# A change to a kernel

A Trainium2 kernel in raw Bass. Each change is traced through the code before it is run; then its result is given, and at the end why.

## The inputs

From the reference program:

~~~python
D_MODEL = 1024
BATCH = 1
SEQ = 128
DEPTH = 1
DEC_BATCH = 1
DEC_SEQ = 128
PAST_LEN = 128
GRID_W = 64
D_S5 = 768
S5_H = 16
N_S5_GROUPS = D_S5 // S5_H
S5_STATE = 64
D_FNET = D_MODEL - D_S5
N_FNET_GROUPS = 4
FNET_GW = D_FNET // N_FNET_GROUPS
N_EXPERTS = 32
TOP_K = 4
D_FF = D_MODEL
SWIGLU_LIMIT = 7.0
SWIGLU_ALPHA = 1.702
RMS_EPS = 1e-6
DT_MIN = 1e-3
DT_MAX = 1e-1
POS_TEMP = 10000.0
kernel_name = 'hymba_s5_fnet_moe_diffusion_step'
_drawn_inputs = setup_inputs
def setup_inputs(seed: int = 0) -> dict:
    key = jax.random.key(seed)
    ks = jax.random.split(key, 32)
    f32 = jnp.float32
    def nrm(k, shape, scale):
        return scale * jax.random.normal(k, shape, f32)
    G, P, H, E, D = N_S5_GROUPS, S5_STATE, S5_H, N_EXPERTS, D_MODEL
    lam_im = jnp.broadcast_to(jnp.pi * jnp.arange(P, dtype=f32), (DEPTH, 2, G, P)) + nrm(ks[7], (DEPTH, 2, G, P), 0.01)
    return {
        'x_prompt': nrm(ks[0], (BATCH, SEQ, D), 1.0),
        'x_sample': nrm(ks[1], (DEC_BATCH, DEC_SEQ, D), 1.0),
        'c': nrm(ks[2], (DEC_BATCH, D), 1.0),
        'state_s5_re': nrm(ks[3], (DEC_BATCH, DEPTH, 2, G, P), 0.3),
        'state_s5_im': nrm(ks[4], (DEC_BATCH, DEPTH, 2, G, P), 0.3),
        'c_ctx': nrm(ks[5], (D,), 1.0),
        'w_ada': nrm(ks[6], (DEPTH, D, 6 * D), D ** -0.5),
        'b_ada': nrm(ks[8], (DEPTH, 6 * D), 0.01),
        'norm1_g': 1.0 + nrm(ks[9], (DEPTH, D), 0.02),
        'w_in': nrm(ks[10], (DEPTH, D, D), D ** -0.5),
        's5_lam_re': -0.5 + nrm(ks[11], (DEPTH, 2, G, P), 0.01),
        's5_lam_im': lam_im,
        's5_log_dt': jax.random.uniform(ks[12], (DEPTH, 2, G), f32, math.log(DT_MIN), math.log(DT_MAX)),
        's5_b_re': nrm(ks[13], (DEPTH, 2, G, P, H), (2 * H) ** -0.5),
        's5_b_im': nrm(ks[14], (DEPTH, 2, G, P, H), (2 * H) ** -0.5),
        's5_c_re': nrm(ks[15], (DEPTH, 2, G, H, P), (2 * P) ** -0.5),
        's5_c_im': nrm(ks[16], (DEPTH, 2, G, H, P), (2 * P) ** -0.5),
        's5_d': nrm(ks[17], (DEPTH, D_S5), 1.0),
        's5_w_glu': nrm(ks[18], (DEPTH, D_S5, D_S5), D_S5 ** -0.5),
        'w_fnet': nrm(ks[19], (DEPTH, N_FNET_GROUPS, FNET_GW, FNET_GW), FNET_GW ** -0.5),
        'w_out': nrm(ks[20], (DEPTH, D, D), D ** -0.5),
        'norm2_g': 1.0 + nrm(ks[21], (DEPTH, D), 0.02),
        'w_router': nrm(ks[22], (DEPTH, D, E), D ** -0.5),
        'b_router': nrm(ks[23], (DEPTH, E), 0.01),
        'w_gate': nrm(ks[24], (DEPTH, E, D, D_FF), D ** -0.5),
        'b_gate': nrm(ks[25], (DEPTH, E, D_FF), 0.01),
        'w_up': nrm(ks[26], (DEPTH, E, D, D_FF), D ** -0.5),
        'b_up': nrm(ks[27], (DEPTH, E, D_FF), 0.01),
        'w_down': nrm(ks[28], (DEPTH, E, D_FF, D), D_FF ** -0.5),
        'b_down': nrm(ks[29], (DEPTH, E, D), 0.01),
        'norm_f_g': 1.0 + nrm(ks[30], (D,), 0.02),
    }
def setup_inputs(seed=0):
    import zlib
    import numpy as np
    out = dict(_drawn_inputs(seed))
    spreads = {}
    factors = {'s5_lam_re': 3.835,
     'b_router': 3.139,
     'b_gate': 8.0,
     'b_up': 8.0,
     'b_down': 8.0,
     'norm_f_g': 2.764}
    for name, (base, spread) in spreads.items():
        noise = np.random.default_rng([zlib.crc32(name.encode()), seed]).standard_normal(out[name].shape)
        drawn = base * np.exp(spread * noise) if base else spread * noise
        out[name] = __import__('jax').numpy.asarray(drawn.astype(out[name].dtype))
    for name, factor in factors.items():
        out[name] = (out[name] * factor).astype(out[name].dtype)
    return out
~~~

## The kernel

This version passes the check below. Parts that the changes do not touch are left out, as marked.

~~~python
import math
from contextlib import ExitStack
import numpy as np
import concourse.bass as bass
from concourse import mybir
F32 = mybir.dt.float32
BF16 = mybir.dt.bfloat16
I32 = mybir.dt.int32
ALU = mybir.AluOpType
ACT = mybir.ActivationFunctionType
AX = mybir.AxisListType
P = 128
D = 1024
L = 128
KD = D // P
CH = 4
NC = L // CH
G = 48
NP = G // 2
HS = 16
# ... lines 21 to 28 left out
HALF = 512
# ... lines 30 to 120 left out
def build(nc, cst_d, pos_d, x_d, params_d, b_d, c_d, rows_d, skip_d, w_ada, w_in5, w_inf, w_glu, w_out, biases, w_router,
          b_router, w_gate, w_up, w_down, norm_f_g, y_prompt, y_sample, new_re, new_im):
    ctx = ExitStack()
    with ctx:
        BASE = 128 + SCRATCH
        SLOT = 4 * D * 4
        RING = BASE
        A_OFF = RING + 3 * SLOT
        B_OFF = A_OFF + 25344
# ... lines 130 to 135 left out
        F_OFF = RING + NSLOT * SLOT
        def at(name, off, shape, dt=F32):
# ... lines 138 to 149 left out
        KK = at("KK", B_OFF, [P, 5, NP, HS])
# ... lines 151 to 153 left out
        T = at("T", B_OFF + 13824, [P, CH, NP, HS])
# ... lines 155 to 160 left out
        rb = at("rb", RING, [P, 3, D])
        h_mid = at("h_mid", RING + 12288, [P, D])
# ... lines 163 to 180 left out
        h2 = at("h2", F_OFF, [P, 2, D])
# ... lines 182 to 206 left out
        GA = MD + 6 * MODW * 4
# ... lines 208 to 225 left out
        ss = at("ss", GA + 3584 + 192, [P, 8])
# ... lines 227 to 231 left out
        yo = at("yo", RING + SLOT, [P, 2, D])
        sq_end = at("sq_end", RING + SLOT + 8192, [P, D])
        def C(name, rows=slice(None)):
# ... lines 235 to 241 stand in the diff
        def sem(name):
# ... lines 243 to 248 stand in the diff
                  ("zT", 3), ("glu", (2, 3, 4)), ("o", (0, 1, 2)), ("xT0", (5, 6)), ("lg0", (4,)), ("xT1", (5,)),
                  ("o3", (3,)), ("xT2", (6,)), ("lg1", (7,)), ("rk", (5,)), ("cu", (7,)), ("tb", (4,)))
        first, bank_of, turn_of, uses = {}, [], [], [0] * 8
        for n_, k_ in STAGES:
            first[n_] = len(bank_of)
            for i_ in range(k_ if isinstance(k_, int) else len(k_)):
                b_ = len(bank_of) % NB if isinstance(k_, int) else k_[i_]
                bank_of.append(b_)
                turn_of.append(uses[b_])
                uses[b_] += 1
        bank_full = sem("bank_full")
        bank_drained = [sem(f"bank_drained{b}") for b in range(8)]
        def bank(stage, i=0):
            return ps[:, bank_of[first[stage] + i], :]
        def claim(pe, stage, i=0):
            n = first[stage] + i
            if turn_of[n]:
                pe.wait_ge(bank_drained[bank_of[n]], turn_of[n])
            return bank(stage, i)
        def filled(eng, stage, i=0):
            eng.wait_ge(bank_full, first[stage] + i + 1)
            return bank(stage, i)
        def drained(ins, stage, i=0):
            ins.then_inc(bank_drained[bank_of[first[stage] + i]], 1)
        def emptied(eng, stage, i=0):
            n = first[stage] + i
            eng.wait_ge(bank_drained[bank_of[n]], turn_of[n] + 1)
        OUT = [[ps[:, dq, tau * QU:(tau + 1) * QU] for dq in range(4)] for tau in range(2)]
# ... lines 277 to 284 stand in the diff
            seen[h_] += 1
        early_in = [sem(f"early_in{i}") for i in range(4)]
        early_used = [sem(f"early_used{i}") for i in range(4)]
        def early_tile(unit):
            h = early_home[unit]
            return spare if h == SPARE else ring[h]
        def early_wait(eng, unit):
            eng.wait_ge(early_in[early_home[unit]], 16 * (early_turn[unit] + 1))
            return early_tile(unit)
        def mod_bank(j):
            b, col = ((5, 0), (7, 0), (6, 0), (6, 1), (7, 0), (5, 0))[j]
            return ps[:, b, col * MODW:(col + 1) * MODW]
        block = ctx.enter_context(nc.Block())
        def tok_rows(j, s):
            b = (j % 2) * 64 + s * 32
            return slice(b, b + 32), j // 2
        def store_tokens(eng, j):
            for s, t in ((0, y_prompt), (1, y_sample)):
                rows, tau = tok_rows(j, s)
                eng.dma_start(t[0].rearrange("(c j) d -> j c d", j=CH)[j], yo[rows, tau, :]).then_inc(sem("y_out"), 16)
# ... lines 305 to 311 left out
                return r.rearrange("p k c -> p (k c)")
            return r.rearrange("p (q k) c -> p q (k c)", q=2)
        def half_of(w, i):
# ... lines 315 to 320 stand in the diff
                sp.dma_start(dst, src).then_inc(sem(s), 16)
            def early(unit):
                h, turn = early_home[unit], early_turn[unit]
                if turn:
                    sp.wait_ge(early_used[h], turn)
                sp.dma_start(early_tile(unit)[:, :, :].rearrange("p k c -> p (k c)"), w_ada[unit[0], unit[1]])\
                    .then_inc(early_in[h], 16)
            load(PT[:, :], params_d, "params_in")
            load(cst[:, :], cst_d, "cst_in")
            early((1, 0))
            load(x_tok[:, :, :].rearrange("p t d -> p (t d)"), x_d, "x_in")
            early((1, 1))
            load(pos[:, :, :].rearrange("p t d -> p (t d)"), pos_d, "pos_in")
            load(Bt[:, :, :, :].rearrange("p r g h -> p (r g h)"), b_d, "b_in")
            sp.wait_ge(sem("cleared"), 4)
# ... lines 336 to 338 left out
            early((0, 0))
            early((0, 1))
            for h in range(2):
                sp.wait_ge(early_used[h], 1)
                load(w5[:, 4 * h:4 * h + 4, :].rearrange("p k c -> p (k c)"), w_in5[:, 4 * h * DS5:4 * (h + 1) * DS5], f"w5_in{h}")
            load(wfn[:, :, :].rearrange("p k c -> p (k c)"), w_inf, "wfn_in")
            for g2 in range(2):
                r0 = 64 * g2 + 32
                load(skip[r0:r0 + 16, :, :].rearrange("p k h -> p (k h)"), skip_d[g2], "skip_in")
            load(wrt[:, :, :].rearrange("p k e -> p (k e)"), w_router, "route_in")
# ... lines 349 to 367 stand in the diff
            load(wout[:, :, :].rearrange("p k c -> p (k c)"), w_out, "wout_in")
            def prefetch(e, i):
                sp.dma_start(slot(e, i), half_of(W6[i][0][0, e], i)).then_inc(unit_in[e][i], 16)
            sp.wait_ge(sem("mod_sums"), 4)
            sp.wait_ge(sem("gs2_ready"), 1)
# ... lines 373 to 375 left out
            sp.wait_ge(early_used[0], seen[0])
            sp.wait_ge(sem("mods_out"), 16 * 2)
            for b in range(4):
                load(rb[32 * b:32 * b + 32, :, :].rearrange("p n d -> p (n d)"),
                     mods_dram[b % 2:b % 2 + 1, 0:3, :].rearrange("s j d -> s (j d)").broadcast_to([32, 3 * D]), "rb_in")
            sp.wait_ge(bank_full, first["y"] + 3)
            for i in (0, 1, 2):
                prefetch(0, i)
            sp.wait_ge(sem("bias_ready"), 1)
            sp.wait_ge(bank_full, first["zT"] + 3)
            prefetch(0, 3)
            sp.wait_ge(sem("yc_ready"), 3)
# ... lines 388 to 391 left out
            sp.wait_ge(sem("x2_ready"), 2)
            load(x_dram[:, 0:D], x_tok[:, 0, :], "kept")
            sp.wait_ge(bank_full, first["o3"] + 1)
            prefetch(1, 2)
            prefetch(1, 3)
            sp.wait_ge(sem("x2_ready"), 4)
            load(x_dram[:, D:2 * D], x_tok[:, 1, :], "kept")
            sp.wait_ge(sem("kept"), 16 * 2)
            sp.wait_ge(bank_full, first["lg1"] + 1)
            sp.wait_ge(sem("h2_ready"), 4)
# ... lines 402 to 405 left out
            sp.wait_ge(sem("tables"), 1)
            with sp.Fori(1, NE // 2) as pair:
                for turn in range(2):
                    e = 2 * pair + turn
                    done = rounds_before(e - 1)
                    for i in range(UNITS_E):
# ... lines 412 to 418 left out
                        sp.wait_ge(unit_used[i], done)
                        sp.dma_start(slot(turn, i), src).then_inc(unit_in[turn][i], 16)
            done = rounds_before(NE - 1)
            sp.wait_ge(unit_used[0], done)
# ... lines 423 to 426 left out
            sp.wait_ge(sem("y_ready"), 1)
            for j in (0, 1):
                store_tokens(sp, j)
            sp.wait_ge(sem("y_out"), 16 * 8)
        def loc_out(copy, b, i):
            kb, r, g2 = i // 4, i // 2 % 2, i % 2
            at0 = g2 * G + 16 * kb
            return copy(SL[:, 1:NC + 1, r, at0:at0 + 16], b.rearrange("p (c x) -> p c x", x=16))
        def uc_out(copy, b, tau, n, jj):
            return copy(uc[:, 24 * n:24 * n + 24, 2 * tau + jj, :],
                        b[64 * jj:64 * jj + 64, 0:384].rearrange("p (g h) -> p g h", h=HS))
        def zt_out(copy, b, kb):
            return copy(zT[:, 2 * kb:2 * kb + 2, :].rearrange("p g (j x) -> p j g x", j=CH),
                        b.rearrange("p (j g x) -> p j g x", j=CH, g=2))
        def one_stream(a, s):
            return a.rearrange("p (a s c) -> p a s c", s=2, c=NC)[:, :, s, :]
        def state_rows(copy, t, d):
            rows = slice(64 * d, 64 * d + 64)
            chunks = slice(NC - 1 - t, NC - 5 - t if t < NC - 4 else None, -1) if d else slice(t, t + 4)
            return copy(SC[rows, :, :, :, :].rearrange("p r g k (s c) -> p (r g k s) c", c=NC)[:, :, chunks],
                        SL[rows, t:t + 4, :, :].rearrange("p t r x -> p (r x) t"))
        @block.gpsimd
        def _(pool):
            pool.memset(mod[:, :], 0.0).then_inc(sem("cleared"), 1)
# ... lines 451 to 475 stand in the diff
            def tr(out, src):
                k = src.shape[0]
                return pe.transpose(out, src, ident[0:k, 0:k])
            def full(ins):
                ins.then_inc(bank_full, 1)
            def mod_half(j, b_):
                out = mod_bank(j)
                w = early_wait(pe, (j, b_))
                for k in range(4):
                    kk = 4 * b_ + k
                    for q in range(4):
                        ins = pe.matmul(out[32 * q:32 * q + 32, :], cs[:, 2 * kk:2 * kk + 32],
                                        w[:, k, q * MODW:(q + 1) * MODW], start=(kk == 0), stop=(kk == 7 and j < 2),
                                        skip_group_check=True)
                ins.then_inc(early_used[early_home[j, b_]], 1)
                if b_ == 0:
                    return
                if j < 2:
                    pe.wait_ge(early_used[early_home[j, b_]], early_turn[j, b_] + 1)
                    pe.sem_inc(sem("mod_filled"), 1)
                    return
                for q in range(4):
                    ins = pe.matmul(out[32 * q:32 * q + 32, :], ident[:, 32 * q:32 * q + 32], mod[:, j * MODW:(j + 1) * MODW],
                                    start=False, stop=True, skip_group_check=True)
                ins.then_inc(sem("mod_filled"), 1)
# ... lines 501 to 529 left out
            mod_half(0, 0)
            mod_half(0, 1)
# ... lines 532 to 538 left out
            def project(n):
                for tau in range(2):
                    b = claim(pe, f"u{n}", tau)
                    for k in range(KD):
                        if n == 0 and tau == 0:
                            if k % 4 == 0:
                                pe.wait_ge(sem(f"w5_in{k // 4}"), 16)
                            pe.wait_ge((sem("hT_act"), sem("hT_dve"))[k // 2 % 2], 2 * (k % 2 + 1) + 4 * (k // 4))
                        ins = pe.matmul(b[:, 0:384], hT[:, k, tau * P:(tau + 1) * P], w5[:, k, n * 384:(n + 1) * 384],
# ... lines 548 to 563 stand in the diff
                for n in range(8):
# ... lines 565 to 577 stand in the diff
                        k = 8 * kb + n
                        for d in range(2):
                            for g2 in range(2):
                                rows = slice(64 * g2, 64 * g2 + 64)
                                u = U[rows, k, :].rearrange("p (s c) -> p s c", c=NC)
                                chunks = u if d == 0 else u[:, :, ::-1]
                                o = banks[g2].rearrange("p (c n s) -> p n s c", n=8, s=2)
                                ins = pe.matmul(o[64 * d:64 * d + 64, n],
# ... lines 586 to 591 stand in the diff
                for k in range(KD):
# ... lines 593 to 599 stand in the diff
            m12 = cst[:, _C["ccbd"][0]:_C["ccbd"][0] + 512]
            for s in range(2):
                b = claim(pe, "Z", s)
# ... lines 603 to 605 left out
            for i in range(4):
                b = claim(pe, "K", i)
                for n in range(6):
                    for g2 in range(2):
                        g = 2 * (6 * i + n) + g2
                        for r in range(2):
                            ins = pe.matmul(b[64 * g2:64 * g2 + 48, n * 80:(n + 1) * 80],
# ... lines 613 to 618 stand in the diff
                for s in range(2):
                    o = b[:, t * 256:(t + 1) * 256].rearrange("p (j s c) -> p s j c", s=2, c=NC)[:, s]
# ... lines 621 to 629 stand in the diff
                    k = 8 * kb + kk
                    for g2 in range(2):
                        rows = slice(64 * g2, 64 * g2 + 64)
                        pe.matmul(b[rows, kk * 64:(kk + 1) * 64], U[rows, k, :], T[rows, :, k, :],
                                  start=(kk == 0), stop=False, skip_group_check=True)
            pe.wait_ge(sem("mod_sums"), 3)
            pe.wait_ge(sem("gs2_ready"), 1)
            turn_rows(ps[:, 7, 0:256], 3)
            turn_rows(ps[:, 7, 256:512], 4).then_inc(sem("mT_full"), 1)
            pe.wait_ge(sem("route_in"), 16 * 2)
            pe.wait_ge(sem("mT_ready"), 1)
            for k in range(KD):
                pe.matmul(ps[0:2, 6, 0:NE], modT2[:, 0, k, :], wrt[:, k, :], start=(k == 0), stop=False, skip_group_check=True)
            pe.matmul(ps[0:2, 6, 0:NE], C("ones", slice(0, 1))[:, 0:2], brt[:, :], start=False, stop=True,
                      skip_group_check=True).then_inc(sem("lgr_full"), 1)
# ... lines 645 to 651 stand in the diff
                    k = 8 * kb + kk
                    for r in range(2):
                        for g2 in range(2):
                            g = 2 * k + g2
                            ins = pe.matmul(b[64 * g2:64 * g2 + 64, kk * 64:(kk + 1) * 64],
                                            SC[:, r, g2, k, :], ca[:, r, 1:5, g, :],
                                            start=False, stop=(r == 1), skip_group_check=True)
                full(ins)
            pe.wait_ge(sem("state"), NC)
            b = claim(pe, "fin")
            for r in range(2):
                ins = tr(b[0:G, r * P:(r + 1) * P], SL[:, NC, r, 0::2])
            full(ins)
            for kb in range(3):
                pe.wait_ge(sem("z_ready"), kb + 1)
                b = claim(pe, "zT", kb)
                for j in range(CH):
                    ins = tr(b[:, j * P:(j + 1) * P], Zg[:, kb, j, :])
# ... lines 670 to 712 left out
            pe.wait_ge(sem("wrs_ready"), 2)
# ... lines 714 to 722 left out
            b = claim(pe, "lg1")
            logits(b, 1, 0)
            pe.wait_ge(sem("x2_ready"), 4)
# ... lines 726 to 737 stand in the diff
                    for dq in range(4):
                        ins = pe.matmul(pX[32 * dq:32 * dq + 32, :], sel[:, tau, :],
                                        h2[:, tau, dq * QU:(dq + 1) * QU], start=(tau == 0), stop=(tau == 1),
                                        skip_group_check=True)
# ... lines 742 to 749 left out
            for tau in range(2):
                ins = pe.matmul(b[0:NE, 64:65], gt[:, tau, :], C("ones")[:, 0:1], start=(tau == 0), stop=(tau == 1))
            pe.matmul(b[:, 0:NE], C("triu"), gt[:, 0, :], start=True, stop=True)
            pe.matmul(b[:, NE:2 * NE], C("ones"), gt[:, 0, :], start=True, stop=False)
            ins = pe.matmul(b[:, NE:2 * NE], C("triu"), gt[:, 1, :], start=False, stop=True)
# ... lines 755 to 757 left out
            full(pe.matmul(b[0:NE, 0:1], C("triu", slice(0, NE))[:, 0:NE], cnt[:, 1:2], start=True, stop=True))
            pe.wait_ge(sem("h2_ready"), 4)
# ... lines 760 to 779 left out
            def expert_round(R, pair, turn):
# ... lines 781 to 817 left out
                for k in range(KD):
# ... lines 819 to 821 left out
                    for dq in range(4):
                        ins = pe.matmul(pY[32 * dq:32 * dq + 32, :], actT[:, k % 2, (k // 2) * 32:(k // 2) * 32 + 32],
                                        w(i)[:, k % 4, dq * QU:(dq + 1) * QU], start=False, stop=(k == KD - 1),
                                        skip_group_check=True)
                    if k % 4 == 3:
                        ins.then_inc(unit_used[i], 1)
# ... lines 828 to 834 stand in the diff
                for turn in range(2):
                    e = 2 * pair + turn
                    with pe.Fori(round_start(e), round_start(e + 1)) as R:
# ... lines 838 to 840 left out
        def _(act):
            def copy_signal(dst, src, stage, i, s):
                drained(act.copy(dst, src), stage, i)
# ... lines 844 to 853 left out
            act.copy(P4[0:64, :, :, :], Ap[0:64, :, 3::-1, :]).then_inc(sem("P4_ready"), 1)
            act.copy(P4[64:128, :, :, :], Ap[64:128, :, 0:4, :]).then_inc(sem("P4_ready"), 1)
            copy_signal(cst[:, _C["ccbd"][0]:_C["ccbd"][0] + 512], filled(act, "m12"), "m12", 0, "m12_ready")
            act.copy(Aj[0:64, :, :, :], Ap[0:64, :, 1:5, :]).then_inc(sem("tables_laid"), 1)
            act.copy(Aj[64:128, :, :, :], Ap[64:128, :, 4:0:-1, :]).then_inc(sem("tables_laid"), 1)
# ... lines 859 to 862 left out
            act.copy(a4(0, 0), per_stream(Ap[:, 0, 4, :])).then_inc(sem("tables_laid"), 1)
            act.copy(a4(0, 1), per_stream(Ap[:, 0, 4, :])).then_inc(sem("tables_laid"), 1)
            act.copy(a4(1, 0), per_stream(Ap[:, 1, 4, :])).then_inc(sem("tables_laid"), 1)
            act.mul(a4(1, 1), per_stream(Ap[:, 1, 4, :]), -1.0).then_inc(sem("tables_laid"), 1)
# ... lines 867 to 871 left out
            act.activation(ss[:, 4:6], ss[:, 0:2], ACT.Sqrt, bias=EPS).then_inc(sem("rms_ready"), 1)
            act.wait_ge(sem("rs_ready"), 1)
            for tau in range(2):
                act.mul(h_tok[:, tau, :], x_tok[:, tau, :], ss[:, 6 + tau:7 + tau]).then_inc(sem("h_ready"), 1)
            def gt_out(r, stage, i, at):
                b = filled(act, stage, i)
                drained(act.copy(GT[:, r, 4 * at:4 * at + 4, :], b.rearrange("p (k x) -> p k x", x=P)), stage, i)
                emptied(act, stage, i)
                act.sem_inc(sem("GT_ready"), 1)
# ... lines 881 to 884 left out
            for k in (0, 1, 4, 5):
# ... lines 886 to 889 left out
                if k % 2 == 1:
                    act.wait_ge(sem("hT_act"), 4 * (k // 4 + 1))
                    act.sem_inc(bank_drained[bank_of[first["hT"] + k // 2]], 1)
            def uc_halves(n):
                for tau in range(2):
                    b = filled(act, f"u{n}", tau)
                    uc_out(act.copy, b, tau, n, 0).then_inc(sem("uc_ready"), 1)
                    drained(uc_out(act.copy, b, tau, n, 1), f"u{n}", tau)
# ... lines 898 to 906 left out
            fwd, bwd = slice(0, 64), slice(64, 128)
            act.copy(bb[fwd, :, :, 0, :], gm[fwd, :, :, 3, :]).then_inc(sem("bb_laid"), 1)
            act.copy(bb[bwd, :, :, 1, :], gm[bwd, :, :, 0, :]).then_inc(sem("bb_laid"), 1)
            act.copy(bb[fwd, 0, :, 2, :], gm[fwd, 0, :, 3, :]).then_inc(sem("bb_laid"), 1)
            act.copy(bb[bwd, 0, :, 2, :], gm[bwd, 0, :, 0, :]).then_inc(sem("bb_laid"), 1)
            act.mul(bb[fwd, 1, :, 2, :], gm[fwd, 1, :, 3, :], -1.0).then_inc(sem("bb_laid"), 1)
            act.mul(bb[bwd, 1, :, 2, :], gm[bwd, 1, :, 0, :], -1.0).then_inc(sem("bb_laid"), 1)
# ... lines 914 to 919 left out
            for i in range(1, 12, 2):
                drained(loc_out(act.copy, filled(act, "loc", i), i), "loc", i)
                emptied(act, "loc", i)
                act.sem_inc(sem("loc_ready_act"), 1)
            def mod_sum(j):
# ... lines 925 to 932 stand in the diff
                ins = act.copy(ufT[:, t, :, :].rearrange("p s (j c) -> p s j c", c=NC),
                               b[:, t * 256:(t + 1) * 256].rearrange("p (j s c) -> p s j c", s=2, c=NC))
# ... lines 935 to 940 stand in the diff
            for i in range(4):
# ... lines 942 to 975 stand in the diff
            for j in range(2):
                act.copy(modT2[:, j, :, :].rearrange("p (q k) s -> p k q s", k=2), mT[:, j, :, :, 0:2])\
                    .then_inc(sem("mT_evac"), 1)
            act.wait_ge(sem("mT_evac"), 2)
            act.sem_inc(sem("mT_ready"), 1)
            mod_sum(5)
            act.copy(lgr[:, NE:NE + 2], C("eye", slice(0, 2))[:, 0:2]).then_inc(sem("lgr_ready"), 1)
            act.wait_ge(sem("lgr_full"), 1)
            act.copy(lgr[:, 0:NE], ps[0:2, 6, 0:NE]).then_inc(sem("lgr_ready"), 1)
# ... lines 985 to 991 stand in the diff
                                       b.rearrange("p (k j h) -> p k j h", j=CH, h=HS), ACT.Gelu_apprx_tanh), "y", kb)
                emptied(act, "y", kb)
                act.sem_inc(sem("z_ready"), 1)
            act.wait_ge(sem("gs2_ready"), 1)
            copy_signal(fso[:, :, :], filled(act, "fin")[0:G, 0:256].rearrange("g (r x) -> g r x", r=2), "fin", 0, "fso_ready")
            for kb in range(3):
                b = filled(act, "zT", kb)
                drained(zt_out(act.copy, b, kb), "zT", kb)
                emptied(act, "zT", kb)
# ... lines 1001 to 1007 left out
            act.activation(ss[:, 2:3], ss[:, 4:5], ACT.Sqrt)
            act.wait_ge(sem("fso_ready"), 1)
            for r, t in ((0, new_re), (1, new_im)):
                for g2 in range(2):
                    act.dma_start(t.rearrange("a b d (k g) p -> (a b g) k d p", g=2)[g2],
                                  fso[NP * g2:NP * g2 + NP, r, :].rearrange("k (d p) -> k d p", d=2))\
                        .then_inc(sem("state_out"), 16)
            def norm2(tau):
                act.wait_ge(sem("x2_ready"), 2 * tau + 2)
                act.activation(h2[:, tau, :], x_tok[:, tau, :], ACT.Square, scale=D ** -0.5, accum_out=ss[:, tau:tau + 1])\
# ... lines 1018 to 1031 stand in the diff
            empty_x(0)
            act.wait_ge(sem("tables"), 1)
            total = act.value_load(tbl[0:1, 2 * NRT + NE:2 * NRT + NE + 1], min_val=NE, max_val=NR)
            with act.Fori(0, total) as R:
# ... lines 1036 to 1039 left out
                act.copy(selT[:, :], pS).then_inc(sem("selT_ready"), 1)
                act.wait_ge(unit_used[5], R + 1)
                act.copy(ys[:, :], pY).then_inc(sem("ys_ready"), 1)
            act.activation(ss[:, 2:3], ss[:, 6:7], ACT.Sqrt)
            for tau in range(2):
                act.wait_ge(sem("x3_ready"), tau + 1)
                act.activation(sq_end[:, :], x_end[:, tau, :], ACT.Square, scale=D ** -0.5, accum_out=ss[:, tau:tau + 1])\
                    .then_inc(sem("ss_ready"), 1)
                act.wait_ge(sem("ss_ready"), 5 + tau)
                act.activation(ss[:, 4 + tau:5 + tau], ss[:, tau:tau + 1], ACT.Sqrt, bias=EPS).then_inc(sem("rms_ready"), 1)
# ... lines 1050 to 1055 left out
        def _(dve):
            n_ = [0]
            def link(ins):
                n_[0] += 1
                ins.then_inc(sem("dve_chain"), 1)
                dve.wait_ge(sem("dve_chain"), n_[0])
# ... lines 1062 to 1137 left out
            dve.sem_inc(sem("rs_ready"), 1)
# ... lines 1139 to 1148 left out
            dve.sem_inc(bank_drained[bank_of[first["m1T"]]], 1)
            for k in (2, 3, 6, 7):
                b = filled(dve, "hT", k // 2)[:, (k % 2) * 256:(k % 2 + 1) * 256]
                for s in range(2):
                    dve.tensor_scalar(one_stream(hT[:, k, :], s), one_stream(b, s), modT1[:, 0, k, s:s + 1],
                                      modT1[:, 1, k, s:s + 1], ALU.mult, ALU.add).then_inc(sem("hT_dve"), 1)
                if k % 2 == 1:
                    dve.wait_ge(sem("hT_dve"), 4 * (k // 4 + 1))
                    dve.sem_inc(bank_drained[bank_of[first["hT"] + k // 2]], 1)
# ... lines 1158 to 1177 left out
            dve.wait_ge(sem("GT_ready"), 12)
# ... lines 1179 to 1188 left out
            for step in range(NC):
# ... lines 1190 to 1192 left out
                dve.tensor_tensor(both(step + 1), both(step + 1), scan_p[:, :, :], ALU.add).then_inc(sem("state"), 1)
                dve.wait_ge(sem("state"), step + 1)
            state_rows(dve.tensor_copy, NC - 4, 1).then_inc(sem("states_laid"), 1)
# ... lines 1196 to 1210 left out
            def residual(tau, dh, stage, i=0):
                h = slice(dh * HALF, (dh + 1) * HALF)
                b = filled(dve, stage, i)
                tt(otmp[:, :], b, rb[:, 0, h], ALU.mult)
                dve.sem_inc(bank_drained[bank_of[first[stage] + i]], 1)
                tt(x_tok[:, tau, h], x_tok[:, tau, h], otmp[:, :], ALU.add)
                dve.sem_inc(sem("x2_ready"), 1)
# ... lines 1218 to 1234 stand in the diff
                                              op0=ALU.mult, op1=ALU.add))
                link(dve.scalar_tensor_tensor(out=lg[:, tau, :], in0=b[:, NE:2 * NE], scalar=rsm[:, tau, 1:2],
                                              in1=lg[:, tau, :], op0=ALU.mult, op1=ALU.add))
                dve.sem_inc(bank_drained[bank_of[first[f"lg{tau}"]]], 1)
            residual(0, 0, "o", 0)
# ... lines 1240 to 1246 stand in the diff
            residual(1, 1, "o3")
            b = filled(dve, "xT2")
            link(dve.tensor_copy(hT[:, 4:8, P:2 * P], b.rearrange("p (k x) -> p k x", x=P)))
            dve.sem_inc(bank_drained[bank_of[first["xT2"]]], 1)
# ... lines 1251 to 1255 left out
            wide = lambda a: a.broadcast_to([P, 2, NE])
# ... lines 1257 to 1263 left out
            a_, b_ = eq
            for sft in (1, 2, 4, 8, 16):
                dve.tensor_copy(b_[:, :, 0:sft], a_[:, :, 0:sft])
                tt(b_[:, :, sft:NE], a_[:, :, sft:NE], a_[:, :, 0:NE - sft], ALU.add)
                a_, b_ = b_, a_
            link(dve.tensor_reduce(r1c[:, 0:2], gt[:, :, :], AX.X, ALU.add))
            tt(a_[:, :, :], a_[:, :, :], wide(r1c[:, 0:2].unsqueeze(2)), ALU.add)
            link(dve.scalar_tensor_tensor(out=a_[:, :, :], in0=a_[:, :, :], scalar=4.0, in1=rank[:, :, :],
                                          op0=ALU.is_le, op1=ALU.mult))
            tt(gt[:, :, :], gt[:, :, :], a_[:, :, :], ALU.add)
            dve.sem_inc(sem("mask_ready"), 1)
# ... lines 1275 to 1281 stand in the diff
                                   ALU.mult, ALU.is_lt))
            link(dve.tensor_reduce(cnt[:, 1:2], full_rounds[:, :], AX.X, ALU.add))
            dve.sem_inc(sem("rounds_ready"), 1)
            link(dve.scalar_tensor_tensor(out=rank[:, :, :], in0=b[:, 0:2 * NE].rearrange("p (t e) -> p t e", e=NE),
                                          scalar=1.0, in1=gt[:, :, :], op0=ALU.add, op1=ALU.mult))
            dve.sem_inc(bank_drained[bank_of[first["rk"]]], 1)
            link(dve.tensor_scalar(rank[:, :, :], rank[:, :, :], -1.0, None, ALU.add))
            for tau in range(2):
                ins = dve.tensor_scalar(sel[:, tau, :], C("iota")[:, 0:SL_], rank[:, tau, 0:1], None, ALU.is_equal)
            ins.then_inc(sem("sel_ready"), 1)
            tt(comb[:, :, :], ex[:, :, :], wide(r1c[:, 6:8].unsqueeze(2)), ALU.mult)
            b = filled(dve, "cu")
            tt(cnt[:, 4:5], b[0:NE, 0:1], cnt[:, 1:2], ALU.add)
            dve.sem_inc(bank_drained[bank_of[first["cu"]]], 1)
            link(dve.tensor_scalar(cmp[:, 0:NRT], C("iota", slice(0, NE))[:, 0:NRT], cnt[:, 4:5], None, ALU.is_ge))
            dve.sem_inc(sem("cmp_ready"), 1)
            def bias_row(e):
                dve.tensor_copy(selb[:, :], cst[0:96, bass.ds(e + _C["eye"][0], 1)].broadcast_to([96, SL_]))\
# ... lines 1300 to 1307 left out
            dve.sem_inc(bank_drained[bank_of[first["tb"]]], 1)
# ... lines 1309 to 1318 left out
            def select(r):
                e, slots = expert_of(r)
# ... lines 1321 to 1324 left out
            def select_weighted(r):
                e, slots = expert_of(r)
# ... lines 1327 to 1383 left out
~~~

## The check

Each version is built for the chip and then run in the instruction-level simulator with its race detector on. The run must end, and the outputs must be finite and agree with the reference within bounds. A version can fail by a data race, a semaphore race, a deadlock, NaN or inf, wrong values, a read of memory that it has not written, or a refusal by the build. The simulator fills memory that was never written with NaN and refuses most reads of bytes that still belong to an earlier tile.

## Change 1, to the kernel above

~~~diff
--- before.py
+++ after.py
@@ -235,7 +235,6 @@
             a, b = _C[name]
             return cst[rows, a:b]
         ps = ctx.enter_context(nc.psum_tensor("ps", [P, 8, HALF], F32))
-        kd_dram = nc.dram_tensor("k_windows", [2, HS, 7 * NP * HS], F32, kind="Internal").ap()
         x_dram = nc.dram_tensor("x_between", [P, 2 * D], F32, kind="Internal").ap()
         mods_dram = nc.dram_tensor("mod_rows_kept", [2, 4, D], F32, kind="Internal").ap()
         S = {}
@@ -243,6 +242,7 @@
             if name not in S:
                 S[name] = ctx.enter_context(nc.semaphore(name))
             return S[name]
+        N_T = 20
         NB = 5
         STAGES = (("m12", 1), ("hT", 4), ("gt0", (6, 0)), ("m1T", (7,)), ("u0", (0, 1)), ("gt0b", (2, 3, 4, 5)), ("gt1", 6),
                   ("u1", 2), ("U", 3), ("loc", 12), ("uf", 1), ("Z", 2), ("K", 4), ("yf", 1), ("y", 3), ("fin", 1),
@@ -277,8 +277,8 @@
         pG, pU, pX, pY = (ps[:, b, 0:QU] for b in (4, 5, 6, 7))
         pA, pS, pT = (ps[:, b, QU:2 * QU] for b in (4, 5, 6))
         SPARE = 3
-        EARLY = (((1, 0), 0), ((1, 1), 1), ((0, 0), 2), ((0, 1), SPARE), ((2, 0), 2), ((2, 1), 2), ((3, 0), 2), ((3, 1), 0),
-                 ((4, 0), 2), ((4, 1), 0), ((5, 0), 1), ((5, 1), 2))
+        EARLY = (((1, 0), 0), ((1, 1), 1), ((0, 0), 2), ((0, 1), SPARE), ((2, 0), 2), ((2, 1), 0), ((3, 0), 2), ((3, 1), 0),
+                 ((4, 0), 2), ((4, 1), 1), ((5, 0), 0), ((5, 1), 2))
         early_home, early_turn, seen = {}, {}, [0] * 4
         for u_, h_ in EARLY:
             early_home[u_], early_turn[u_] = h_, seen[h_]
@@ -315,6 +315,12 @@
             if i < 4:
                 return w.rearrange("(b p k) c -> b p (k c)", b=2, p=P)[i % 2]
             return w.rearrange("(b q p k) c -> b p q (k c)", b=2, q=2, p=P)[i % 2]
+        def lags(eng, g2, jj, i, n, x, m):
+            if n:
+                r0 = 64 * g2
+                eng.dma_start(T[r0 + 16 * jj:r0 + 16 * jj + 16, i:i + n, :, :].rearrange("p i k h -> p (i k h)"),
+                              KK[r0 + 16 * x:r0 + 16 * x + 16, m:m + n, :, :].rearrange("p m k h -> p (m k h)"))\
+                    .then_inc(sem("T_in"), 16)
         @block.sync
         def _(sp):
             def load(dst, src, s):
@@ -349,19 +355,24 @@
             sp.wait_ge(early_used[SPARE], 1)
             for r in range(2):
                 load(ca[:, r, 0, :, :].rearrange("p g h -> p (g h)"), c_d[:, r * G * HS:(r + 1) * G * HS], "c_in")
-            for unit in ((2, 0), (2, 1), (3, 0)):
-                early(unit)
+            early((2, 0))
             sp.wait_ge(bank_full, first["u1"] + 2)
-            for unit in ((3, 1), (4, 0), (4, 1)):
+            for unit in ((2, 1), (3, 0), (3, 1), (4, 0)):
                 early(unit)
             sp.wait_ge(bank_full, first["uf"] + 1)
-            for unit in ((5, 0), (5, 1)):
+            for unit in ((4, 1), (5, 0), (5, 1)):
                 early(unit)
-            sp.wait_ge(bank_full, first["K"] + 4)
+            sp.wait_ge(sem("KK_ready"), 4)
+            for jj in range(CH):
+                lags(sp, 1, jj, 0, jj, 1, 5 - jj)
+                lags(sp, 1, jj, jj + 1, CH - 1 - jj, 0, 1)
+            sp.wait_ge(sem("skip_added"), 2)
+            for jj in range(CH):
+                lags(sp, 1, jj, jj, 1, 2, 0)
             load(wglu[:, :, :].rearrange("p k c -> p (k c)"), w_glu, "wglu_in")
             sp.wait_ge(bank_full, first["yf"] + 1)
             load(brt[:, :], b_router, "route_in")
-            sp.wait_ge(sem("kd_out"), 16 * 6)
+            sp.wait_ge(sem("T_in"), 16 * N_T)
             load(braw[:, :, :].rearrange("p n d -> p (n d)"), biases, "braw_in")
             for i in (1, 2):
                 sp.wait_ge(early_used[i], seen[i])
@@ -451,25 +462,45 @@
             pool.memset(gains[:, :, :], 0.0).then_inc(sem("cleared"), 1)
             pool.memset(cs[:, :], 0.0).then_inc(sem("cleared"), 1)
             pool.memset(bb[:, :, :, :, :], 0.0).then_inc(sem("cleared"), 1)
+            def lay_backward(t):
+                pool.wait_ge(sem("state"), t + 3)
+                state_rows(pool.tensor_copy, t, 1).then_inc(sem("states_back"), 1)
+                pool.wait_ge(sem("states_back"), t // CH + 1)
+            pool.wait_ge(sem("GT_ready"), 12)
+            for t in (0, 4, 8):
+                lay_backward(t)
             pool.wait_ge(sem("skip_in"), 32)
             pool.wait_ge(sem("KK_ready"), 4)
             for g2 in range(2):
                 r0 = 64 * g2 + 32
                 pool.tensor_tensor(KK[r0:r0 + 16, 0, :, :], KK[r0:r0 + 16, 0, :, :], skip[r0:r0 + 16, :, :], ALU.add)\
                     .then_inc(sem("skip_added"), 1)
+            pool.wait_ge(sem("skip_added"), 2)
+            for t in (12, 16):
+                lay_backward(t)
             pool.wait_ge(sem("mod_sums"), 3)
             pool.tensor_tensor(mod[:, 4 * MODW:5 * MODW], mod[:, 4 * MODW:5 * MODW], gains[:, 1, :], ALU.mult)\
                 .then_inc(sem("gs2_ready"), 1)
+            pool.wait_ge(sem("gs2_ready"), 1)
+            lay_backward(20)
             pool.wait_ge(sem("mT_ready"), 1)
             for s in range(2):
                 pool.tensor_tensor(wrs[:, :, s, :], wrt[:, :, :], modT2[:, 1, :, s].unsqueeze(2).broadcast_to([P, KD, NE]),
                                    ALU.mult).then_inc(sem("wrs_ready"), 1)
+            pool.wait_ge(sem("wrs_ready"), 2)
+            lay_backward(24)
             pool.wait_ge(sem("rb_in"), 16 * 4)
             for tau in range(2):
                 pool.wait_ge(sem("x2_ready"), 2 * tau + 2)
                 if tau:
                     pool.wait_ge(sem("h2_ready"), 2)
                 pool.tensor_tensor(h_mid[:, :], x_tok[:, tau, :], rb[:, 2, :], ALU.mult).then_inc(sem("hg_ready"), 1)
+                pool.wait_ge(sem("hr_ready"), tau + 1)
+                for b_ in range(2):
+                    h = slice(b_ * HALF, (b_ + 1) * HALF)
+                    natural = lambda a: a.rearrange("p (r kk k) -> p r kk k", kk=2, k=2)
+                    pool.tensor_tensor(h2[:, tau, h].rearrange("p (kk r k) -> p r kk k", kk=2, k=2), natural(h_mid[:, h]),
+                                       natural(rb[:, 1, h]), ALU.add).then_inc(sem("h2_ready"), 1)
         @block.tensor
         def _(pe):
             ident = C("ident")
@@ -548,16 +579,12 @@
                                         start=(k == 0), stop=(k == KD - 1))
                     full(ins)
             project(0)
-            pe.wait_ge(bank_drained[6], 1)
-            mod_half(2, 0)
             for i in range(4):
                 gt_bank(0, "gt0b", i, 2 + i)
             pe.wait_ge(sem("gm_ready"), 2)
             for i in range(6):
                 gt_bank(1, "gt1", i, i)
-            mod_half(2, 1)
             project(1)
-            mod_half(3, 0)
             pe.wait_ge(sem("uc_ready"), 8)
             for i in range(3):
                 b = claim(pe, "U", i)
@@ -565,13 +592,12 @@
                     k = 8 * i + n
                     ins = tr(b[:, n * 64:(n + 1) * 64], uc[:, 2 * k:2 * k + 2, :, :].rearrange("p g j h -> p (g j h)"))
                 full(ins)
-            mod_half(3, 1)
+            pe.wait_ge(bank_drained[6], 1)
+            mod_half(2, 0)
             pe.wait_ge(sem("U_ready"), 3)
             pe.wait_ge(sem("GT_ready"), 12)
             pe.wait_ge(sem("bb_ready"), 1)
             for kb in range(3):
-                if kb == 2:
-                    mod_half(4, 0)
                 for r in range(2):
                     banks = [claim(pe, "loc", 4 * kb + 2 * r + g2) for g2 in range(2)]
                     for n in range(8):
@@ -586,6 +612,8 @@
                                                 GT[rows, r, k, 64 * d:64 * d + 64], chunks, start=True, stop=True)
                                 if n == 7 and d == 1:
                                     full(ins)
+            mod_half(2, 1)
+            mod_half(3, 0)
             pe.wait_ge(sem("wfn_in"), 16)
             b = claim(pe, "uf")
             for t in range(2):
@@ -593,7 +621,7 @@
                     ins = pe.matmul(b[:, t * 256:(t + 1) * 256], wfn[:, k, t * P:(t + 1) * P], hT[:, k, :],
                                     start=(k == 0), stop=(k == KD - 1))
             full(ins)
-            mod_half(4, 1)
+            mod_half(3, 1)
             pe.wait_ge(sem("ca_ready"), 1)
             pe.wait_ge(sem("ufT_ready"), 1)
             pe.wait_ge(sem("m12_ready"), 1)
@@ -613,6 +641,7 @@
                                             bb[:, r, g, :, :].rearrange("p x h -> p (x h)"), ca[:, r, :, g, :],
                                             start=(r == 0), stop=(r == 1))
                 full(ins)
+            mod_half(4, 0)
             pe.wait_ge(sem("Zs_ready"), 2)
             b = claim(pe, "yf")
             for t in range(2):
@@ -621,9 +650,10 @@
                     pe.matmul(o, Zs[:, s, t, 0:P], C("cosL"), start=True, stop=False)
                     ins = pe.matmul(o, Zs[:, s, t, P:2 * P], C("sinL"), start=False, stop=True)
             full(ins)
+            mod_half(4, 1)
             mod_half(5, 0)
             mod_half(5, 1)
-            pe.wait_ge(sem("T_in"), 16 * 8)
+            pe.wait_ge(sem("T_in"), 16 * N_T)
             for kb in range(3):
                 b = claim(pe, "y", kb)
                 for kk in range(8):
@@ -645,7 +675,8 @@
             pe.wait_ge(sem("lgr_ready"), 2)
             pe.matmul(ps[:, 6, 256:256 + NE + 2], C("ssel", slice(0, 2)), lgr[:, :], start=True, stop=True)\
                 .then_inc(sem("lgc_full"), 1)
-            pe.wait_ge(sem("states_laid"), NC // 2)
+            pe.wait_ge(sem("states_laid"), NC // CH + 1)
+            pe.wait_ge(sem("states_back"), NC // CH - 1)
             for kb in range(3):
                 b = bank("y", kb)
                 for kk in range(8):
@@ -726,12 +757,6 @@
             turn_x2(claim(pe, "xT2"), 1, 1)
             pe.wait_ge(sem("xT_ready"), 4)
             full(logits(b, 1, 1))
-            for b_ in range(4):
-                pe.wait_ge(bank_drained[b_], uses[b_])
-                ins = pe.matmul(ps[:, b_, :].rearrange("p (a x) -> p a x", x=64), ident[0:32, :],
-                                ident[0:32, 64:128].unsqueeze(1).broadcast_to([32, 8, 64]), start=True, stop=True,
-                                skip_group_check=True)
-            ins.then_inc(sem("out_cleared"), 1)
             def gather(r):
                 pe.wait_ge(sem("sel_ready"), r + 1)
                 for tau in range(2):
@@ -828,7 +853,7 @@
             for bb_ in range(8):
                 if uses[bb_]:
                     pe.wait_ge(bank_drained[bb_], uses[bb_])
-            pe.wait_ge(sem("out_cleared"), 1)
+            pe.wait_ge(sem("out_cleared"), 4)
             def round_start(e):
                 return pe.value_load(tbl[0:1, bass.ds(e + 2 * NRT, 1)], min_val=0, max_val=NR)
             with pe.Fori(0, NE // 2) as pair:
@@ -925,8 +950,6 @@
                 act.wait_ge(sem("mod_filled"), max(j, 3) + 1)
                 act.activation(mod[:, j * MODW:(j + 1) * MODW], mod_bank(j), ACT.Identity, bias=1.0 if j == 4 else 0.0)\
                     .then_inc(sem("mod_sums"), 1)
-            mod_sum(2)
-            mod_sum(3)
             act.wait_ge(sem("ca_ready"), 1)
             b = filled(act, "uf")
             for t in range(2):
@@ -935,6 +958,11 @@
             drained(ins, "uf")
             emptied(act, "uf")
             act.sem_inc(sem("ufT_ready"), 1)
+            def lay_states(t, halves=(0,)):
+                act.wait_ge(sem("state"), t + 3)
+                for d in halves:
+                    state_rows(act.copy, t, d).then_inc(sem("states_laid"), 1)
+            lay_states(0)
             for s in range(2):
                 b = filled(act, "Z", s)
                 copy_signal(Zs[:, s, :, :], b.rearrange("p (t x) -> p t x", x=256), "Z", s, "Zs_ready")
@@ -942,34 +970,21 @@
                 b = filled(act, "K", i)
                 copy_signal(KK[:, :, 6 * i:6 * i + 6, :].rearrange("p m k h -> p k m h"),
                             b[:, 0:480].rearrange("p (k m h) -> p k m h", m=5, h=HS), "K", i, "KK_ready")
-            lag = NP * HS
-            def lay_states(t, halves=2):
-                act.wait_ge(sem("state"), t + 3)
-                for d in range(halves):
-                    state_rows(act.copy, t, d).then_inc(sem("states_laid"), 1)
-            def windows_out(g2, x, slots, lags):
-                r0 = 64 * g2 + 16 * x
-                act.dma_start(kd_dram[g2, :, lags.start * lag:lags.stop * lag],
-                              KK[r0:r0 + 16, slots, :, :].rearrange("p m k h -> p (m k h)")).then_inc(sem("kd_out"), 16)
+                if i < 2:
+                    lay_states(4 + 4 * i)
             act.wait_ge(sem("KK_ready"), 4)
-            for g2 in range(2):
-                windows_out(g2, 0, slice(1, 4), slice(4, 7))
-                windows_out(g2, 1, slice(2, 5), slice(0, 3))
+            for jj in range(CH):
+                lags(act, 0, jj, 0, jj, 1, 5 - jj)
+                lags(act, 0, jj, jj + 1, CH - 1 - jj, 0, 1)
             act.wait_ge(sem("skip_added"), 2)
-            for g2 in range(2):
-                windows_out(g2, 2, slice(0, 1), slice(3, 4))
+            for jj in range(CH):
+                lags(act, 0, jj, jj, 1, 2, 0)
             b = filled(act, "yf")
             copy_signal(ycT[:, NCT:KD, :], b.rearrange("p (t x) -> p t x", x=256), "yf", 0, "yf_ready")
-            lay_states(0)
-            act.wait_ge(sem("kd_out"), 16 * 6)
-            for g2 in range(2):
-                for jj in range(CH):
-                    r0 = 64 * g2 + 16 * jj
-                    act.dma_start(T[r0:r0 + 16, :, :, :].rearrange("p i k h -> p (i k h)"),
-                                  kd_dram[g2, :, (3 - jj) * lag:(7 - jj) * lag]).then_inc(sem("T_in"), 16)
-            lay_states(4)
+            mod_sum(2)
+            mod_sum(3)
             mod_sum(4)
-            for t in (8, 12, 16, 20):
+            for t in (12, 16, 20):
                 lay_states(t)
             act.wait_ge(sem("mT_full"), 1)
             mT = ps[:, 7, :].rearrange("p (j k q r) -> p j k q r", j=2, k=2, q=4)
@@ -985,7 +1000,7 @@
             lay_states(24)
             act.wait_ge(sem("lgc_full"), 1)
             act.copy(lgc[:, :], ps[:, 6, 256:256 + NE + 2]).then_inc(sem("lgc_ready"), 1)
-            lay_states(28, 1)
+            lay_states(28, (0,))
             for kb in range(3):
                 b = filled(act, "y", kb)
                 drained(act.activation(Zg[:, kb, :, :].rearrange("p j (k h) -> p k j h", h=HS),
@@ -1018,14 +1033,24 @@
                     .then_inc(sem("ss_ready"), 1)
                 act.wait_ge(sem("ss_ready"), 3 + tau)
                 act.activation(ss[:, 4 + tau:5 + tau], ss[:, tau:tau + 1], ACT.Sqrt, bias=EPS).then_inc(sem("rms_ready"), 1)
+            def scale_row(tau):
+                act.wait_ge(sem("hg_ready"), tau + 1)
+                act.wait_ge(sem("rs_ready"), tau + 2)
+                act.mul(h_mid[:, :], h_mid[:, :], ss[:, 6 + tau:7 + tau]).then_inc(sem("hr_ready"), 1)
             norm2(0)
+            scale_row(0)
             for tau, i, stage, n in ((0, 0, "xT0", 0), (0, 1, "xT0", 1), (1, 0, "xT1", 0)):
                 b = filled(act, stage, n)
                 copy_signal(hT[:, 4 * i:4 * i + 4, tau * P:(tau + 1) * P], b.rearrange("p (k x) -> p k x", x=P),
                             stage, n, "xT_ready")
             norm2(1)
+            scale_row(1)
             act.wait_ge(sem("lmax_ready"), 1)
             act.activation(ex[:, :, :], eq[0][:, :, :], ACT.Exp).then_inc(sem("ex_ready"), 1)
+            for b_ in range(4):
+                act.wait_ge(bank_drained[b_], uses[b_])
+                act.mul(ps[:, b_, :].rearrange("p (a x) -> p a x", x=P), C("ident").unsqueeze(1).broadcast_to([P, 4, P]), 0.0)\
+                    .then_inc(sem("out_cleared"), 1)
             def empty_x(r):
                 act.wait_ge(sem("gathered"), r + 1)
                 act.copy(Xs[:, :], pX).then_inc(sem("Xs_ready"), 1)
@@ -1218,17 +1243,8 @@
             def scales(tau):
                 dve.wait_ge(sem("rms_ready"), 2 + tau)
                 link(dve.reciprocal(ss[:, 6 + tau:7 + tau], ss[:, 4 + tau:5 + tau]))
+                dve.sem_inc(sem("rs_ready"), 1)
                 tt(rsm[:, tau, :], lgc[:, NE:NE + 2], ss[:, 6 + tau:7 + tau].broadcast_to([P, 2]), ALU.mult)
-            def modulate(tau):
-                dve.wait_ge(sem("hg_ready"), tau + 1)
-                for b_ in range(2):
-                    h = slice(b_ * HALF, (b_ + 1) * HALF)
-                    for kk in range(2):
-                        natural = lambda a: a.rearrange("p (r kk k) -> p r kk k", kk=2, k=2)[:, :, kk, :]
-                        link(dve.scalar_tensor_tensor(out=h2[:, tau, h].rearrange("p (kk r k) -> p kk r k", kk=2, k=2)[:, kk],
-                                                      in0=natural(h_mid[:, h]), scalar=ss[:, 6 + tau:7 + tau],
-                                                      in1=natural(rb[:, 1, h]), op0=ALU.mult, op1=ALU.add))
-                    dve.sem_inc(sem("h2_ready"), 1)
             def logits(tau):
                 b = filled(dve, f"lg{tau}")
                 link(dve.scalar_tensor_tensor(out=lg[:, tau, :], in0=b[:, 0:NE], scalar=rsm[:, tau, 0:1], in1=lgc[:, 0:NE],
@@ -1240,7 +1256,6 @@
             residual(0, 1, "o", 1)
             dve.wait_ge(sem("lgc_ready"), 1)
             scales(0)
-            modulate(0)
             residual(1, 0, "o", 2)
             dve.wait_ge(sem("state_out"), 64)
             logits(0)
@@ -1275,7 +1290,6 @@
             tt(ex[:, :, :], ex[:, :, :], gt[:, :, :], ALU.mult)
             link(dve.tensor_reduce(r1c[:, 4:6], ex[:, :, :], AX.X, ALU.add))
             link(dve.reciprocal(r1c[:, 6:8], r1c[:, 4:6]))
-            modulate(1)
             b = filled(dve, "rk")
             link(dve.tensor_scalar(cnt[:, 0:1], b[0:NE, 64:65], 1.0, None, ALU.max))
             link(dve.tensor_scalar(full_rounds[:, :], C("iota", slice(0, NE))[:, 0:8], float(SL_), cnt[:, 0:1],
~~~

### Trace

1. The diff, in order.
   - `kd_dram` goes; `N_T = 20` comes in.
   - `EARLY` gets new homes.
   - `lags` copies KK to T by DMA directly.
   - The sync queue gets a new order of `early` loads, half of the T copies, and `T_in` in place of `kd_out`.
   - Pool gets `lay_backward` (SL to SC, `states_back`) and the h2 add (`hr_ready`, `h2_ready`).
   - TensorE gets moved `mod_half` calls and new counts on `T_in`, `states_laid`, `states_back`, `out_cleared`. Its zeroing of banks 0–3 goes.
   - ScalarE gets forward-only `lay_states`, the other T copies, moved `mod_sum(2)` and `mod_sum(3)`, `scale_row`, and the zeroing of banks 0–3.
   - VectorE loses `modulate`; `scales` now increments `rs_ready`.

2. Does `N_T` match? Per g2 the first loop gives jj=0: n=0 (skipped) and 3; jj=1: 1 and 2; jj=2: 2 and 1; jj=3: 3 and 0 (skipped). That is six copies. The diagonal adds four, so ten per g2 and 20 in all. TensorE and sync wait for the full 320, which no subset of the DMAs can meet.

3. Are the T contents the same? Formerly T row-block jj, index i held lag 3-jj+i. Lags 0–2 came from x=1 slots 2–4, lag 3 from x=2 slot 0, lags 4–6 from x=0 slots 1–3. For i<jj the slot is 2+3-jj+i, so it starts at 5-jj with n=jj, x=1: the first call. For i>jj the slot is i-jj, starting at 1: the second. For i=jj it is x=2, m=0: the third. At jj=3, `KK[..., 2:5]` goes to T 0:3, inside five slots. The values agree.

4. Do those copies race with the Pool's skip add? The add writes rows r0+32..r0+47, slot 0. The early copies read rows r0..r0+31 only, after `KK_ready` 4. The diagonals wait for `skip_added` 2. Later, `braw` waits for all of `T_in`, so KK and T reads and writes have landed.

5. Early tiles: turns come out as home 0: (1,0),(2,1),(3,1),(5,0); home 1: (1,1),(4,1); home 2: (0,0),(2,0),(3,0),(4,0),(5,1). `seen` is [4,2,5,1]. Could home 0 be overwritten while w5 is read? The w5 halves are loaded after `early_used[0]` and `early_used[1]`, suggesting that they share those homes. The (2,1) load now stands after `bank_full` for u1, and home 1 is loaded only after uf, as before. Both readers have finished by then.

6. Does that order deadlock? Sync issues (2,0), waits for u1, issues (2,1), then (3,0) needs `early_used[2]` 2, given by `mod_half(2, 0)` after U. (3,1) needs `early_used[0]` 2, given by `mod_half(2, 1)` after loc. (4,0) needs (3,0) used, which precedes uf. After uf, (4,1) needs `early_used[1]` 1, (5,0) needs (3,1) used, (5,1) needs (4,0) used after K. None of these TensorE steps needs a load that sync has not yet reached; wfn and c were issued earlier.

7. PSUM of the modulation: j=2 and j=3 share bank 6. `mod_half(3, 0)` starts only after the last j=2 data pass, but the bias matmul for j=2 is also inside `mod_half(2, 1)`, so clearing bits costs nothing. `mod_sum(2)` waits for `mod_filled` 4, after j=3 has finished. Bank 6 is written again after `mod_sums` 3, which ScalarE reaches in the order 2, 3, 4. Bank 7's `turn_rows` has the same wait.

8. State counts: ScalarE lays forward t=0, 4, 8, 12, 16, 20, 24, 28, eight; VectorE adds t=28 backward, so nine, equal to `NC // CH + 1`. Pool lays seven, t=0 to 24, equal to `NC // CH - 1`. For t=0 indices 0..3 need `state` 3; for t=24, 27. The reversed slice for t=24 is 7..4. The two engines write different partition halves of SC.

9. Is SC free this early? Its address and the scan's opening lines are left out. Visible facts: Pool waits for `GT_ready` 12 and `state` 3, and ScalarE's first lay follows uf. Whether SC shares bytes with an operand of Z or K cannot be seen, so no fault can be rested on it. T, at `B_OFF + 13824`, is written only after `KK_ready` 4, and ScalarE reaches that after waiting for `state` 11; the former guard was weaker in this respect.

10. Does early state work block anything? Pool needs `state` 11 before the skip add; ScalarE needs the same in the K loop. The printed scan line needs only its own `state`; its left-out lines are not guessed at. Loc has been drained by ScalarE before `lay_states(0)`. So `skip_added`, T, y and gs2 follow in turn.

11. h2: Pool writes `h_mid`, `hg_ready`; ScalarE waits for `rs_ready` tau+2 and scales in place; Pool waits for `hr_ready` and adds `rb[:, 1]`. `rs_ready` is 1 after the first norm, 2 after `scales(0)`, 3 after the second call, whose line is left out. `link` waits for the reciprocal before the increment. ScalarE's Square into h2 precedes `hr_ready` through `ss_ready`. For tau=1, Pool overwrites `h_mid` after `h2_ready` 2, its own adds. The total remains 4.

12. Is the h2 index order right? Output `(kk r k)` viewed as r, kk, k against inputs `(r kk k)` viewed the same: the former two-kk loop in one instruction. It has three free dimensions; the Trainium skill, on scalar operands, gives the tensor-tensor layout as three 3-D patterns. All operands are SBUF, which the Pool may use.

13. ScalarE stalls in `scale_row(0)` before emptying xT0. Its sources are residuals of `o` and `scales(0)`, which precede `logits(0)` on VectorE, so no cycle. `norm2(1)` precedes `scale_row(1)`, giving `rms_ready` first.

14. Zeroing: `act.mul` writes identity times 0.0, fp32, to banks 0–3, each after `bank_drained[b]` reaches `uses[b]`; no later stage claims these banks. TensorE waits for `out_cleared` 4. Now the written-bits are left as found. The Trainium skill's PSUM page says a zero seed is safe either way: set bits add to 0, clear bits overwrite. The expert matmuls into `OUT` are left out, but the purpose of the clearing implies accumulation; columns are disjoint per tau.

15. Weighing: every printed count closes. The riskiest new access is the early writing of SC by Pool and ScalarE, whose sharing is not printed; its order with the final y matmuls is closed by `pe.wait_ge(sem("states_back"), NC // CH - 1)` and the wait before it. The zeroing without written-bits is closed by the zero seed and `out_cleared` 4. The forecast is a pass, with an unseen overlap under SC as the remaining risk.

Verdict before the run: it passes the check (chance of passing: 77 in 100).

### Result

The version passed the check.

## Why change 1 passed

A near version failed with a data race:

~~~text
RaceCondition: Serialization hazard (Pool instruction with Q7 core 0 reading SBUF partitions 96-111 then Pool instruction with Q7 core 2 reading SBUF partitions 96-111): the earlier instruction is Pool instruction #14 and engine Pool is only synchronized with Pool instructions through #11 when the current instruction issues; two Q7 cores both reading, or both writing, the same 16 SBUF partitions at the same time can corrupt data and hang the Pool engine (seen on trn2 hardware). Make the Pool engine wait for the earlier instruction's completion before it issues the current one.
Earlier instruction:
[cut]
~~~

From that version to this one:

~~~diff
--- before.py
+++ after.py
@@ -476,4 +476,5 @@
                 pool.tensor_tensor(KK[r0:r0 + 16, 0, :, :], KK[r0:r0 + 16, 0, :, :], skip[r0:r0 + 16, :, :], ALU.add)\
                     .then_inc(sem("skip_added"), 1)
+            pool.wait_ge(sem("skip_added"), 2)
             for t in (12, 16):
                 lay_backward(t)
@@ -481,4 +482,5 @@
             pool.tensor_tensor(mod[:, 4 * MODW:5 * MODW], mod[:, 4 * MODW:5 * MODW], gains[:, 1, :], ALU.mult)\
                 .then_inc(sem("gs2_ready"), 1)
+            pool.wait_ge(sem("gs2_ready"), 1)
             lay_backward(20)
             pool.wait_ge(sem("mT_ready"), 1)
@@ -486,4 +488,5 @@
                 pool.tensor_tensor(wrs[:, :, s, :], wrt[:, :, :], modT2[:, 1, :, s].unsqueeze(2).broadcast_to([P, KD, NE]),
                                    ALU.mult).then_inc(sem("wrs_ready"), 1)
+            pool.wait_ge(sem("wrs_ready"), 2)
             lay_backward(24)
             pool.wait_ge(sem("rb_in"), 16 * 4)
~~~

The weakest place is the Pool queue, where `lay_backward` now follows instructions whose operands start at another partition. The rule comes from the message: two Q7 cores both reading the same 16 partitions need a completion wait between them. The Trainium skill's GPSIMD page agrees that consecutive Pool instructions are no barrier between cores. Cores count from the operand's start.

The message does not name the code lines. By its partitions the pair is the skip add for `g2` = 1, where `r0` is 96 and core 0 reads 96–111, then `lay_backward(12)`, whose `rows` for `d` = 1 start at 64, so core 2 reads 96–111. The `state` wait in `lay_backward` says nothing about the add. The line `pool.wait_ge(sem("skip_added"), 2)` closes that pair.

The gains product and the `wrs` products presumably start at partition 0, their rows being full, so core 4 reads 64–79, where core 0 of the next lay reads. `pool.wait_ge(sem("gs2_ready"), 1)` and `pool.wait_ge(sem("wrs_ready"), 2)` close those; their absence alone was not run. In the other direction, `pool.wait_ge(sem("states_back"), t // CH + 1)` holds the next instruction. The kernel before the change had no Pool lays. Its skip adds, which start at 32 and 96, and the gains product after them do meet on the same partitions, but `pool.wait_ge(sem("mod_sums"), 3)` stood between them, and ScalarE reached its third sum, `mod_sum(4)`, only after `act.wait_ge(sem("skip_added"), 2)`. The pass settles nothing about a chip.

The trace in hindsight. The forecast was right. Step 10's "Loc has been drained by ScalarE" is shown only for the banks of `for i in range(1, 12, 2)`; the draining of the others is not printed. The counts in steps 2, 6, 8 and 11 decided it: 20 copies on `T_in`, nine on `states_laid`, seven on `states_back`. But apart from the `h2_ready` order in step 11 the trace never tested Pool instructions against each other, and nowhere by their cores: step 8 compares only "The two engines", and step 15 names SC as the riskiest access, so the three waits that the near version lacked went unmentioned. Step 9 rested on left-out lines for SC's address; the pass settles that doubt for the simulator. Step 14 took the accumulation of the expert matmuls from their purpose, since those lines are left out; the pass gave the right values there.

To carry over. When work is moved to Pool, list each neighbouring pair of Pool instructions with different start partitions, map cores from each start, and require a wait on the earlier one's completion wherever two cores meet on the same 16 partitions.
